# A change to a kernel

A Trainium2 kernel in raw Bass for eight cores. Each change is traced through the code before it is run; then its result is given, and at the end why.

## The inputs

From the reference program:

~~~python
D_MODEL = 1024
BATCH = 8
SEQ = 2048
DEPTH = 1
DEC_BATCH = 128
DEC_SEQ = 8
PAST_LEN = 16384
PAGE_SIZE = 128
RET_HEADS = 4
RET_DK = D_MODEL // RET_HEADS
RET_DV = D_MODEL // RET_HEADS
RET_WIDTH = RET_HEADS * RET_DV
RET_CHUNK = 128
ROPE_BASE = 10000.0
CONV_DIM = D_MODEL
CONV_WIDTH = 3
MEM_LEN = 256
MEM_HEADS = 4
MEM_HEAD_DIM = D_MODEL // MEM_HEADS
MEM_WIDTH = MEM_HEADS * MEM_HEAD_DIM
N_BRANCH = 3
EPS = 1e-6
IN_SIZES = (RET_HEADS * RET_DK, RET_HEADS * RET_DK, RET_WIDTH, RET_WIDTH,
            CONV_DIM, CONV_DIM, CONV_DIM, CONV_DIM,
            MEM_WIDTH, MEM_WIDTH, N_BRANCH * D_MODEL)
IN_TOTAL = sum(IN_SIZES)
kernel_name = 'hybrid_retention_shortconv_memxattn_step'
def setup_inputs(seed: int = 0) -> dict:
    key = jax.random.key(seed)
    ks = jax.random.split(key, 24)
    f32 = jnp.float32
    nrm = lambda k, s, sc: jax.random.normal(k, s, f32) * sc
    return {
        'x_prompt': nrm(ks[0], (BATCH, SEQ, D_MODEL), 1.0),
        'x_sample': nrm(ks[1], (DEC_BATCH, DEC_SEQ, D_MODEL), 1.0),
        'state_ret': nrm(ks[2], (DEPTH, DEC_BATCH, RET_HEADS, RET_DK, RET_DV), 0.5),
        'state_conv': nrm(ks[3], (DEPTH, DEC_BATCH, CONV_WIDTH - 1, CONV_DIM), 1.0),
        'cache_mem_k': nrm(ks[4], (DEPTH, DEC_BATCH, MEM_LEN, MEM_HEADS, MEM_HEAD_DIM), 1.0),
        'cache_mem_v': nrm(ks[5], (DEPTH, DEC_BATCH, MEM_LEN, MEM_HEADS, MEM_HEAD_DIM), 1.0),
        'mem_prompt': nrm(ks[6], (BATCH, MEM_LEN, D_MODEL), 1.0),
        'norm_g': 1.0 + nrm(ks[7], (DEPTH, D_MODEL), 0.02),
        'w_in': nrm(ks[8], (DEPTH, D_MODEL, IN_TOTAL), D_MODEL ** -0.5),
        'b_gate': nrm(ks[9], (DEPTH, N_BRANCH * D_MODEL), 0.02),
        'ret_norm_g': 1.0 + nrm(ks[10], (DEPTH, RET_HEADS, RET_DV), 0.02),
        'conv_w': nrm(ks[11], (DEPTH, CONV_WIDTH, CONV_DIM), CONV_WIDTH ** -0.5),
        'conv_b': nrm(ks[12], (DEPTH, CONV_DIM), 0.02),
        'w_ret_o': nrm(ks[13], (DEPTH, RET_WIDTH, D_MODEL), RET_WIDTH ** -0.5),
        'w_conv_o': nrm(ks[14], (DEPTH, CONV_DIM, D_MODEL), CONV_DIM ** -0.5),
        'w_mem_o': nrm(ks[15], (DEPTH, MEM_WIDTH, D_MODEL), MEM_WIDTH ** -0.5),
        'w_out': nrm(ks[16], (DEPTH, D_MODEL, D_MODEL), D_MODEL ** -0.5),
        'mem_norm_g': 1.0 + nrm(ks[17], (DEPTH, D_MODEL), 0.02),
        'w_mem_kv': nrm(ks[18], (DEPTH, D_MODEL, 2 * MEM_WIDTH), D_MODEL ** -0.5),
        'final_norm_g': 1.0 + nrm(ks[19], (D_MODEL,), 0.02),
    }
~~~

## The kernel

This version passes the check below. Parts that the changes do not touch are left out, as marked.

~~~python
import contextlib
import numpy as np
import concourse.bass as bass
import concourse.mybir as mybir
from concourse.bass_utils import run_bass_kernel_spmd
F32 = mybir.dt.float32
BF16 = mybir.dt.bfloat16
AF = mybir.ActivationFunctionType
ALU = mybir.AluOpType
AX = mybir.AxisListType
NCORES = 8
D = 1024
LP = 2048
NB = 16
LS = 8
NS = NB * LS
NT = LP + NS
NTILE = NT // 128
PAST = 16384
EPS = 1e-6
# ... lines 21 to 23 left out
class Tally:
# ... lines 25 to 35 left out
    def up(self, *key):
        return self._count(1, key)
    def dma(self, *key):
        return self._count(16, key)
    def at(self, *key):
        return self.sem, self.numbers[key] if self.final else self.numbers.get(key, 1)
    def end(self):
        return self.sem, max(self.numbers.values(), default=1)
def _consts():
# ... lines 45 to 56 left out
    epsC = EPS * np.exp(-2.0 * lg64[None, :] * (j[:, None] + 1.0))
# ... lines 58 to 111 left out
def _program(numbers, final):
# ... lines 113 to 130 left out
    yp = dout("yp", [LP, D]); ys = dout("ys", [NS, D])
# ... lines 132 to 134 left out
    with contextlib.ExitStack() as es:
        def sb(name, shape, dt=F32):
            return es.enter_context(nc.sbuf_tensor(name, list(shape), dt))
        def tally(name, beside=None):
            sem = None if beside else es.enter_context(nc.semaphore(name))
            return Tally(sem, numbers.setdefault(name, {}), final, beside)
# ... lines 141 to 148 left out
        epsb = sb("epsb", [128, 2])
        svec = sb("svec", [128, 64]); hbg = sb("hbg", [128, 24])
        ssb = sb("ssb", [128, 64])
# ... lines 152 to 156 left out
        def F(off, n, parts=128):
            return work[0:parts, off:off + n]
        def H(off, n, parts=128):
            return work[0:parts, off:off + n // 2].bitcast(BF16)
        c_in = tally("c_in"); svec_mm = tally("svec_mm"); gx_mm = tally("gx_mm"); dve_const = tally("dve_const"); pool_const = tally("pool_const")
        g_in = tally("g_in")
        w_in = [tally("w_in%d" % i) for i in range(NSLOT)]
        x_in = [tally("x_in%d" % i) for i in range(6)]
        x_sq = tally("x_sq"); x_var = tally("x_var"); x_rstd = tally("x_rstd", x_var); x_norm = tally("x_norm")
        x_tr = tally("x_tr"); x_lo = tally("x_lo"); x_hi = tally("x_hi")
        sc_in = tally("sc_in"); sc_mm = tally("sc_mm"); sc_out = tally("sc_out")
        cv_mm = tally("cv_mm"); cu_out = tally("cu_out"); pre_out = tally("pre_out"); cv_out = tally("cv_out")
        halo = tally("halo"); tap1 = tally("tap1"); tap2 = tally("tap2", tap1); silu_out = tally("silu_out")
        cb_out = tally("cb_out"); ob_cv = tally("ob_cv"); tail_mm = tally("tail_mm"); tail_out = tally("tail_out")
        tail_in = tally("tail_in"); o_nc = tally("o_nc")
        m_in = [tally("m_in%d" % i) for i in range(2)]; m_sq = tally("m_sq", x_sq); m_var = tally("m_var", x_var); m_rstd = tally("m_rstd", x_var)
        m_norm = tally("m_norm", x_norm); m_tr = tally("m_tr"); m_out = tally("m_out", x_norm)
        kv_mm = tally("kv_mm"); kv_sb = tally("kv_sb"); kv_stg = tally("kv_stg")
        o_kv = [tally("o_kv%d" % i) for i in range(2)]
        y_mm = tally("y_mm"); gl_mm = tally("gl_mm"); gl_out = tally("gl_out"); y_out = tally("y_out"); merged = tally("merged")
        ring_in = [tally("ring_in%d" % i) for i in range(4)]
        mz = tally("mz")
        mq_mm = tally("mq_mm"); mq_out = tally("mq_out"); mg_mm = tally("mg_mm"); mg_th = tally("mg_th"); mg_out = tally("mg_out")
        sq_mm = tally("sq_mm"); sq_out = tally("sq_out"); sg_mm = tally("sg_mm"); sg_th = tally("sg_th")
        sc_sum = tally("sc_sum"); s_max = tally("s_max"); sgs_out = tally("sgs_out", s_max); s_exp = tally("s_exp"); s_rec = tally("s_rec", s_max); s_p = tally("s_p", s_max)
        sp_tr = tally("sp_tr"); sp_out = tally("sp_out", s_max); so_out = tally("so_out", s_max); sf_tr = tally("sf_tr"); sf_out = tally("sf_out")
        at_mm = tally("at_mm"); at_max = tally("at_max"); at_exp = tally("at_exp"); at_rec = tally("at_rec", at_max); at_p = tally("at_p", at_max)
        pt_tr = tally("pt_tr"); pt_out = tally("pt_out"); av_mm = tally("av_mm"); av_out = tally("av_out")
        hc_in = tally("hc_in"); mask_in = tally("mask_in"); masks_in = tally("masks_in")
        cs_in = [tally("cs_in%d" % i) for i in range(2)]
        ss_in = [tally("ss_in%d" % i) for i in range(6)]; o_nrs = [tally("o_nrs%d" % i) for i in range(6)]
        r_mm = tally("r_mm"); r_prod = tally("r_prod"); r_rot = tally("r_rot");
        vg_mm = tally("vg_mm"); v_out = tally("v_out"); rg_silu = tally("rg_silu")
        kt_tr = tally("kt_tr"); kt_out = tally("kt_out"); rs_mm = tally("rs_mm"); rs_out = tally("rs_out")
        o_mm = tally("o_mm"); st_mm = tally("st_mm"); st_out = tally("st_out"); st_bf = tally("st_bf"); o_nrp = tally("o_nrp")
        o_sq = tally("o_sq"); o_var = tally("o_var"); o_rstd = tally("o_rstd", o_var); o_norm = tally("o_norm")
        ot_tr = tally("ot_tr"); ot_out = tally("ot_out")
        sr_mm = tally("sr_mm"); sr_prod = tally("sr_prod"); sr_rot = tally("sr_rot"); sv_mm = tally("sv_mm"); sg_out = tally("sg_out", rg_silu)
        rss_mm = tally("rss_mm"); rss_out = tally("rss_out"); qs_out = tally("qs_out", rss_out); kts_tr = tally("kts_tr"); kts_out = tally("kts_out")
        kd_out = tally("kd_out"); ss_bf = tally("ss_bf"); sx_mm = tally("sx_mm"); sk_mm = tally("sk_mm"); ss_new = tally("ss_new")
# ... lines 197 to 203 stand in the diff
        hb = [early[:, 12288 + i * 1024:12288 + (i + 1) * 1024] for i in range(4)]
        t_cu = [F(i * 512, 512) for i in range(2)]
        t_cv = [F(1024 + i * 512, 512) for i in range(3)]
        t_th = [F(2560 + i * 512, 512) for i in range(3)]
        pre = [F(4096 + i * 516, 514) for i in range(4)]
        preS = [F(6160 + i * 160, 160).rearrange("p (b r) -> p b r", r=10) for i in range(2)]
        scT = F(6480, 256).rearrange("p (c r) -> p c r", c=8)
        tl = F(6736, 272).rearrange("p (c r) -> p c r", c=8)
        memx = [F(7008 + i * 1024, 1024) for i in range(2)]
        memb = [H(9056 + i * 512, 1024) for i in range(2)]
        sctm = F(10080, 1024, 32)
        svt = F(11104, 128, 64)
        xjunk = H(11360, 1024)
        grow = F(12000, 1024, 1); onef = F(13024, 128, 1)
        tst = F(12000, 1024, 34)
        memT = H(13024, 2048).rearrange("p (k m) -> p k m", k=8)
        KT = H(14048, 2048).rearrange("p (k m) -> p k m", k=8)
        Vp = H(15072, 2048).rearrange("p (t d) -> p t d", t=2)
        stg = [F(4096 + i * 512, 512) for i in range(2)]
        t_gl = [F(i * 512, 512) for i in range(4)]
        t_gl2 = [F(11776 + i * 512, 512) for i in range(4)]
        t_y2 = [gaux[:, i * 512:(i + 1) * 512] for i in range(2)]
        mq = [H(i * 512, 1024) for i in range(2)]
        mp = [H(1024 + i * 512, 1024) for i in range(2)]
        mpt = [H(2048 + i * 512, 1024) for i in range(2)]
        mg = [F(3072 + i * 512, 512) for i in range(4)]
        qms = H(5120, 1024); pms = H(10752, 1024)
        kvf = [H(6144 + i * 1024, 2048) for i in range(4)]
        kvr = [v.rearrange("p (j c m) -> p j c m", j=4, c=2) for v in kvf]
        gs = [F(10240, 256), F(11296, 256)]; Ps = H(10496, 256); osb = H(10624, 256)
        nmx = [F(11264 + i * 8, 4) for i in range(2)]
        rdx = [F(11268 + i * 8, 4) for i in range(2)]
        nm_s = F(11280, 1); rd_s = F(11281, 1)
        tmp = [F(i * 512, 512) for i in range(4)]
        rq = [H(2048, 1024), H(3072, 1024)]; rk = H(2560, 1024)
        vtm = H(3584, 1024).rearrange("p (c e) -> p c e", c=4)
        kdt = H(4096, 1024).rearrange("p (x e) -> p x e", x=8)
        onb = H(4608, 1024).rearrange("p (c e) -> p c e", c=4)
        stm = H(5120, 512)
        gate = [F(5376 + i * 256, 256) for i in range(5)]
# ... lines 244 to 259 left out
        fx = [F(2048 + i * 1024, 1024) for i in range(6)]
        fsq = [H(8192, 1024), H(11008, 1024)]
        wo = [H(11776 + i * 2048, 4096).rearrange("p (k n) -> p k n", k=8) for i in range(2)]
        gfin = F(15872, 1024)
# ... lines 264 to 696 left out
        def pe_last(pe):
# ... lines 698 to 726 left out
            for t in range(10, NTILE):
                pe_final(pe, t)
        def pe_final(pe, t):
# ... lines 730 to 736 left out
            for j in range(2):
                if t >= 2:
                    pe.wait_ge(*f_add.at(t - 2, j))
                mm8(pe, bank[4 + 2 * (t % 2) + j][:], lambda k: mgd[:, k, t * 128:(t + 1) * 128], lambda k: wo[j][:, k, :]).then_inc(*f_mm.up(t, j))
        def wait_wo(pe, j):
            pe.wait_ge(*wo_in.at(1))
        def scalar(act):
# ... lines 744 to 749 left out
            for i, (c, g) in enumerate(items):
# ... lines 751 to 755 left out
                if g == 1 and 2 <= c < 4:
                    t = c - 2
                    act.wait_ge(*m_in[t].at(t))
                    act.activation(out=memb[t], in_=memx[t], func=AF.Square, scale=1.0 / 32, accum_out=ssb[:, 16 + t:17 + t]).then_inc(*m_sq.up(t))
# ... lines 760 to 769 left out
                act.activation(out=v3(t_cv[i % 3][:, 0:n]), in_=cur, func=AF.Identity, bias=cbias[:, c:c + 1], scale=cw[:, 2, c:c + 1]).then_inc(*cv_out.up(i))
# ... lines 771 to 780 left out
        def act_xsq(act, t):
            act.wait_ge(*x_in[t % 6].at(t))
            if t > 0:
                act.wait_ge(*x_sq.at(t - 1))
            if t >= 6:
                act.wait_ge(*x_var.at(t - 6))
            act.activation(out=xjunk, in_=xbuf[t % 6], func=AF.Square, scale=1.0 / 32, accum_out=ssb[:, t % 6:t % 6 + 1]).then_inc(*x_sq.up(t))
        def act_xstat(act, i):
            for t in (2 * i + 6, 2 * i + 7):
                if t < NTILE:
# ... lines 791 to 808 left out
        def act_pgroup(act, b, q):
# ... lines 810 to 815 left out
            act.activation(out=t[:, 0:n], in_=pbank(b, q, 1)[:, 0:n], func=AF.Tanh, bias=hbg[:, col:col + 1], scale=0.5).then_inc(*gl_out.up(b, q))
        def act_mq(act, i):
            for d in range(2):
# ... lines 819 to 821 left out
                act.activation(out=mq[i % 2][:, d * 512:d * 512 + 512], in_=bank[mnum['q', (i, d)] % 2][:], func=AF.Copy, scale=1.0 / 16).then_inc(*mq_out.up(i, d))
        def act_mg(act, i, e):
# ... lines 824 to 828 left out
            act.activation(out=mg[(i % 2) * 2 + e], in_=bank[mnum['g', (i, e)] % 2][:], func=AF.Tanh, scale=0.5).then_inc(*mg_th.up(i, e))
        def act_msq(act, h):
# ... lines 831 to 834 left out
            for d in range(2):
                ins = act.activation(out=diag(qms, d), in_=four(bank[mnum['sq', (h,)] % 2][:, d * 128:d * 128 + 128]), func=AF.Copy, scale=1.0 / 16)
# ... lines 837 to 840 left out
            act.activation(out=gs[h % 2], in_=bank[mnum['sg', (h,)] % 2][:, 0:256], func=AF.Tanh, scale=0.5).then_inc(*sg_th.up(h))
        def act_mem(act):
# ... lines 843 to 847 left out
            for i in range(16):
# ... lines 849 to 851 left out
                for c in range(4):
# ... lines 853 to 856 left out
                    act.activation(out=mp[i % 2][:, c * 256:(c + 1) * 256], in_=bank[2 + c // 2][:, (c % 2) * 256:(c % 2) * 256 + 256], func=AF.Exp,
                                   bias=nmx[i % 2][:, c:c + 1], scale=1.0, accum_out=rdx[i % 2][:, c:c + 1]).then_inc(*at_exp.up(i, c))
                if i < 15:
                    act_mq(act, i + 1)
                    act_mg(act, i + 1, 0)
                    if g == 2:
                        act.wait_ge(*s_max.at(h))
                        act.activation(out=Ps, in_=bank[7][:, 0:256], func=AF.Exp, bias=nm_s, scale=1.0, accum_out=rd_s).then_inc(*s_exp.up(h))
# ... lines 865 to 887 left out
        def act_squares(act, s):
            for c in range(4):
# ... lines 890 to 892 left out
                act.activation(out=scr[c % 2], in_=bank[4 + c // 2][:, (c % 2) * 256:(c % 2) * 256 + 256], func=AF.Square, scale=1.0 / 16,
                               accum_out=o_stat[s % 2][:, c:c + 1]).then_inc(*o_sq.up(s, c))
        def act_vg(act, s, c):
# ... lines 896 to 899 left out
            act.activation(out=vtm[:, c, :], in_=bank[c][:, 0:256], func=AF.Copy, scale=kdecC[:, s // 4:s // 4 + 1]).then_inc(*v_out.up(s, c))
# ... lines 901 to 906 left out
        def act_ot(act, s):
            h, g = s // 4, s % 4
            act.wait_ge(*ot_tr.at(s))
            for e in range(2):
                act.activation(out=ob[:, h * 2 + e, sl(g)], in_=bankh[7][:, e * 512:(e + 1) * 512], func=AF.Copy, scale=gretT[:, h * 2 + e:h * 2 + e + 1]).then_inc(*ot_out.up(s, e))
        def act_ssq(act, h):
# ... lines 913 to 917 left out
            for e in range(2):
                act.activation(out=sxq[:, e * 128:(e + 1) * 128], in_=bank[6][:, e * 128:(e + 1) * 128], func=AF.Square, scale=1.0 / 16).then_inc(*sx_sq.up(h, e))
        def act_sroot(act, h):
# ... lines 921 to 923 left out
            act.activation(out=srs, in_=bank[6][:, 256:384], func=AF.Sqrt, bias=epsb[:, 0:1], scale=1.0).then_inc(*sx_root.up(h))
# ... lines 925 to 950 left out
                    act_squares(act, s - 1)
                    act_sample(act, 4 * s - 3)
                act_vg(act, s, 0)
                if s > 0:
                    act_sample(act, 4 * s - 2)
                act_vg(act, s, 1)
                if s > 0:
                    act_sample(act, 4 * s - 1)
                act_vg(act, s, 2)
                act_kt(act, s)
                act_vg(act, s, 3)
                if g == 0:
                    act_svg(act, h)
                if s > 0:
                    act_ot(act, s - 1)
        def act_last(act):
            act_state(act, 15, 0)
            act_state(act, 15, 1)
            act_sample(act, 60)
            for g in range(5):
                n = width(g)
                for c in range(8):
                    q = g * 8 + c
                    act.wait_ge(*gl_mm.at(0, q))
                    if q >= 4:
                        act.wait_ge(*y_out.at(0, q - 4))
                    elif q == 0:
                        act.wait_ge(*r_rot.at(15, 1, 1))
                    act.activation(out=u_gl[q % 4][:, 0:n], in_=bank[2 * (q % 2) + 1][:, 0:n], func=AF.Tanh, bias=hbg[:, c:c + 1], scale=0.5).then_inc(*gl_out.up(0, q))
                    if g == 0:
                        if c == 0:
                            act_state(act, 15, 2)
                        if c < 3:
                            act_sample(act, 61 + c)
                        if c == 2:
                            act_squares(act, 15)
                        if c == 6:
                            act_ot(act, 15)
                            act_ssq(act, 3)
                        if c == 7:
# ... lines 991 to 998 stand in the diff
                act.wait_ge(*f_sq.at(t - 2))
            elif t == 0:
                act.wait_ge(*rs_out.at(15))
                act.wait_ge(*o_mm.at(15, 1))
            act.activation(out=fsq[t % 2], in_=fx[t % 6], func=AF.Square, scale=1.0 / 32, accum_out=ssb[:, 24 + t % 6:25 + t % 6]).then_inc(*f_sq.up(t))
        def vector(dve):
            dve.wait_ge(*c_in.at('ident'))
            dve.tensor_copy(out=idb[:], in_=idf[:]).then_inc(*dve_const.up('idb'))
            dve.wait_ge(*svec_mm.at())
            dve.tensor_copy(out=svec[:], in_=bank[0][:, 0:64]).then_inc(*dve_const.up('svec0'))
            dve.wait_ge(*dve_const.at('svec0'))
            dve.tensor_scalar(out=hbg[:], in0=bg, scalar1=0.5, scalar2=None, op0=ALU.mult).then_inc(*dve_const.up('svec'))
            dve.wait_ge(*gx_mm.at())
            for j in range(2):
                ins = dve.tensor_copy(out=gaux[:, j * 512:(j + 1) * 512], in_=bank[1 + j][:])
            ins.then_inc(*dve_const.up('gain'))
            dve.wait_ge(*dve_const.at('gain'))
            dve_xnorm(dve, 0)
            dve_xnorm(dve, 1)
            dve_xnorm(dve, 2)
            dve_xhi(dve, 1)
            dve_xnorm(dve, 3)
            dve_xhi(dve, 3)
            for i, (c, g) in enumerate(items):
                n = width(g)
                def v3(a):
                    return a if g < 4 else a.rearrange("p (b t) -> p b t", t=8)
                if g < 4:
                    p = pre[i % 4]
                    cur, m1, m2 = p[:, 2:514], p[:, 1:513], p[:, 0:512]
                else:
                    p = preS[c % 2]
                    cur, m1, m2 = p[:, :, 2:10], p[:, :, 1:9], p[:, :, 0:8]
                q = 4 * i
                tc = t_cv[i % 3][:, 0:n]
                if 0 < i < 7:
                    dve_xnorm(dve, 2 * i + 4)
                if 0 < i < 6:
                    dve_xnorm(dve, 2 * i + 5)
                dve.wait_ge(*cv_mm.at(i, 1))
# ... lines 1039 to 1047 left out
                dve.tensor_tensor(out=cur, in0=v3(bank[(q + 1) % 6][:, 0:n]), in1=v3(t_cu[i % 2][:, 0:n]), op=ALU.mult).then_inc(*pre_out.up(i))
# ... lines 1049 to 1054 left out
                if g == 2 and 2 <= c < 4:
# ... lines 1056 to 1058 left out
                    dve.scalar_tensor_tensor(out=memb[t], in0=memx[t], scalar=ssb[:, 16 + t:17 + t], in1=gaux[:], op0=ALU.mult, op1=ALU.mult).then_inc(*m_norm.up(t))
                dve.wait_ge(*cv_out.at(i))
                dve.wait_ge(*halo.at(i))
                dve.scalar_tensor_tensor(out=v3(tc), in0=m1, scalar=cw[:, 1, c:c + 1], in1=v3(tc), op0=ALU.mult, op1=ALU.add).then_inc(*tap1.up(i))
# ... lines 1063 to 1069 left out
                dve.scalar_tensor_tensor(out=v3(tc), in0=m2, scalar=cw[:, 0, c:c + 1], in1=v3(tc), op0=ALU.mult, op1=ALU.add).then_inc(*tap2.up(i))
                dve.wait_ge(*tap2.at(i))
                dve.wait_ge(*cv_mm.at(i, 2))
                dve.tensor_tensor(out=tc, in0=bank[(q + 2) % 6][:, 0:n], in1=tc, op=ALU.mult).then_inc(*cb_out.up(i))
# ... lines 1074 to 1078 left out
        def dve_xnorm(dve, t):
# ... lines 1080 to 1082 left out
            dve.scalar_tensor_tensor(out=hb[t % 4], in0=xbuf[t % 6], scalar=ssb[:, t % 6:t % 6 + 1], in1=gaux[:], op0=ALU.mult, op1=ALU.mult).then_inc(*x_norm.up(t))
# ... lines 1084 to 1102 left out
        def dve_pgroup(dve, b, q):
# ... lines 1104 to 1108 left out
            if b == 1:
                dve.scalar_tensor_tensor(out=mgd[:, c, sl(g)], in0=t_gl[q % 4][:, 0:n], scalar=1.0, in1=y, op0=ALU.add, op1=ALU.mult).then_inc(*y_out.up(b, q))
            else:
                if q >= 2:
                    dve.wait_ge(*merged.at(b, q - 2))
                dve.scalar_tensor_tensor(out=t_y2[q % 2][:, 0:n], in0=t_gl2[q % 4][:, 0:n], scalar=1.0, in1=y, op0=ALU.add, op1=ALU.mult).then_inc(*y_out.up(b, q))
        def dve_mg(dve, i, e):
            t = mg[(i % 2) * 2 + e]
            dve.wait_ge(*mg_th.at(i, e))
            dve.scalar_tensor_tensor(out=t, in0=t, scalar=1.0, in1=bank[mnum['g', (i, e)] % 2][:], op0=ALU.add, op1=ALU.mult).then_inc(*mg_out.up(i, e))
        def dve_msg(dve, h):
            dve.wait_ge(*sg_th.at(h))
            dve.scalar_tensor_tensor(out=gs[h % 2], in0=gs[h % 2], scalar=1.0, in1=bank[mnum['sg', (h,)] % 2][:, 0:256], op0=ALU.add, op1=ALU.mult).then_inc(*sgs_out.up(h))
        def dve_mem(dve):
# ... lines 1123 to 1125 left out
            for i in range(16):
# ... lines 1127 to 1135 left out
                dve.reciprocal(out=rdx[i % 2], in_=rdx[i % 2]).then_inc(*at_rec.up(i))
                dve.wait_ge(*at_rec.at(i))
                for c in range(4):
                    dve.tensor_scalar(out=P[:, c * 256:(c + 1) * 256], in0=P[:, c * 256:(c + 1) * 256], scalar1=rdx[i % 2][:, c:c + 1], scalar2=0.5,
                                      op0=ALU.mult, op1=ALU.mult).then_inc(*at_p.up(i, c))
# ... lines 1141 to 1153 left out
                if g == 2:
                    dve.wait_ge(*s_exp.at(h))
                    dve.reciprocal(out=rd_s, in_=rd_s).then_inc(*s_rec.up(h))
                    dve.wait_ge(*s_rec.at(h))
                    dve.tensor_scalar(out=Ps, in0=Ps, scalar1=rd_s, scalar2=0.5, op0=ALU.mult, op1=ALU.mult).then_inc(*s_p.up(h))
                if g == 3:
# ... lines 1160 to 1163 left out
                    dve.tensor_tensor(out=osb, in0=bank[7][:, 0:256], in1=gs[h % 2], op=ALU.mult).then_inc(*so_out.up(h))
                for e in range(2):
# ... lines 1166 to 1169 left out
                    dve.tensor_tensor(out=ob[:, h * 2 + e, sl(g)], in0=bank[4 + e][:], in1=mg[(i % 2) * 2 + e], op=ALU.mult).then_inc(*av_out.up(i, e))
# ... lines 1171 to 1181 left out
        def dve_state(dve, s, c):
# ... lines 1183 to 1192 left out
            else:
                dve.wait_ge(*(st_out.at(s, c - 1) if c > 0 else st_out.at(s - 1, 3)))
                dve.scalar_tensor_tensor(out=S32[c % 2], in0=S32[1 - c % 2], scalar=CDC[h], in1=bank[4 + c % 2][:], op0=ALU.mult, op1=ALU.add).then_inc(*st_out.up(s, c))
        def dve_rot(dve, s, x):
# ... lines 1197 to 1205 left out
            dve.tensor_tensor(out=tmp[0], in0=p1, in1=cs, op=ALU.mult).then_inc(*r_prod.up(s, x, 0))
            dve.tensor_tensor(out=tmp[1], in0=p2, in1=sn, op=ALU.mult).then_inc(*r_prod.up(s, x, 1))
            dve.tensor_tensor(out=tmp[2], in0=p1, in1=sn, op=ALU.mult).then_inc(*r_prod.up(s, x, 2))
            dve.tensor_tensor(out=tmp[3], in0=p2, in1=cs, op=ALU.mult).then_inc(*r_prod.up(s, x, 3))
        def dve_srot(dve, h):
# ... lines 1211 to 1216 left out
            for i, (d, tab) in enumerate(((0, cs), (1, sn), (0, sn), (1, cs))):
                dve.tensor_tensor(out=tmp[i][:, 0:256].rearrange("p (x t) -> p x t", x=2), in0=b4[:, :, d, :], in1=tab, op=ALU.mult).then_inc(*sr_prod.up(h, i))
        def dve_sscore(dve, h):
# ... lines 1220 to 1224 left out
            dve.tensor_tensor(out=stmS, in0=bank[6][:, 384:512], in1=maskSf, op=ALU.mult).then_inc(*rss_out.up(h))
            for d in range(2):
                ins = dve.tensor_tensor(out=rqdS[:, d * 128:(d + 1) * 128].rearrange("p (b t) -> p b t", t=8), in0=rS[:, d, 0, :].rearrange("p (b t) -> p b t", t=8),
                                        in1=qdecS[:, h, :].unsqueeze(1).to_broadcast([128, NB, 8]), op=ALU.mult)
            ins.then_inc(*qs_out.up(h))
        def dve_snorm(dve, h):
            dve.wait_ge(*sx_root.at(h))
            dve.reciprocal(out=srs, in_=srs).then_inc(*sx_rstd.up(h))
# ... lines 1233 to 1235 left out
            for e in range(2):
                dve.scalar_tensor_tensor(out=snorm[:, e * 128:(e + 1) * 128], in0=bank[6][:, e * 128:(e + 1) * 128], scalar=gretT[:, h * 2 + e:h * 2 + e + 1],
                                         in1=srs, op0=ALU.mult, op1=ALU.mult).then_inc(*sx_norm.up(h, e))
        def dve_norm(dve, s):
# ... lines 1240 to 1242 left out
            for c in range(4):
                ins = dve.scalar_tensor_tensor(out=onb[:, c, :], in0=bank[4 + c // 2][:, (c % 2) * 256:(c % 2) * 256 + 256], scalar=o_rs[s % 2][:, c:c + 1],
                                               in1=gate[(4 * s + c) % 5], op0=ALU.mult, op1=ALU.mult)
            ins.then_inc(*o_norm.up(s))
        def dve_sample(dve, n):
            dve.wait_ge(*sk_mm.at(n))
            dve.scalar_tensor_tensor(out=Ss32[n % 6], in0=Ss32[n % 6], scalar=CDS[n // 16], in1=bank[7][:], op0=ALU.mult, op1=ALU.add).then_inc(*ss_new.up(n))
        def dve_ret(dve):
            for s in range(16):
# ... lines 1252 to 1258 left out
                        dve_snorm(dve, h - 1)
                dve_rot(dve, s, 1)
                if s > 0:
                    dve_sample(dve, 4 * s - 4)
                    dve_norm(dve, s - 1)
                    dve_sample(dve, 4 * s - 3)
                if g == 0:
                    dve_srot(dve, h)
                if s > 0:
                    dve_sample(dve, 4 * s - 2)
                    dve_sample(dve, 4 * s - 1)
                dve.wait_ge(*rs_mm.at(s))
                if g == 0:
                    dve.wait_ge(*mask_in.at(h))
                dve.tensor_tensor(out=stm.rearrange("p (c t) -> p c t", c=4), in0=bank[5][:].rearrange("p (c t) -> p c t", c=4),
                                  in1=maskC[h % 2].unsqueeze(1).to_broadcast([128, 4, 128]), op=ALU.mult).then_inc(*rs_out.up(s))
                dve_state(dve, s, 0)
                dve_state(dve, s, 1)
                if g == 0:
                    dve_sscore(dve, h)
        def dve_last(dve):
            for g in range(5):
                n = width(g)
                for c in range(8):
                    q = g * 8 + c
                    dve.wait_ge(*gl_out.at(0, q))
                    if q >= 4:
                        dve.wait_ge(*merged.at(0, q - 4))
                    dve.scalar_tensor_tensor(out=u_y[q % 4][:, 0:n], in0=u_gl[q % 4][:, 0:n], scalar=1.0, in1=bank[2 * (q % 2)][:, 0:n],
                                             op0=ALU.add, op1=ALU.mult).then_inc(*y_out.up(0, q))
                    if g == 0:
                        if c < 2:
                            dve_state(dve, 15, 2 + c)
                        if c < 4:
                            dve_sample(dve, 60 + c)
                        if c == 3:
                            dve_norm(dve, 15)
                        if c == 7:
                            dve_snorm(dve, 3)
                    elif c % 2 and g < 4 and 4 * g + c // 2 >= 6:
# ... lines 1299 to 1308 stand in the diff
            if t > 0:
                dve_fnorm(dve, t - 1)
        def dve_fnorm(dve, t):
            s = ssb[:, 24 + t % 6:25 + t % 6]
            dve.wait_ge(*f_rstd.at(t))
            if t == 0:
                dve.wait_ge(*g_in.at('final'))
            dve.scalar_tensor_tensor(out=fx[t % 6], in0=fx[t % 6], scalar=s, in1=gfin, op0=ALU.mult, op1=ALU.mult).then_inc(*f_out.up(t))
        def w_load(pool, i):
            if i >= NBLK:
                return
            if i >= NSLOT:
                pool.wait_ge(*w_last(i - NSLOT))
            pool.dma_start(out=wsl[i % NSLOT][:].rearrange("p k n -> p (k n)"), in_=wb[i]).then_inc(*w_in[i % NSLOT].dma(i))
        def w_last(i):
            if i < W_P1:
                return cv_mm.at(inum[i, 4], 3)
            if i < W_MEM:
                j = (i - W_P1) // 2
                return gl_mm.at(1, j * 10 + 9) if (i - W_P1) % 2 == 0 else kv_mm.at(j * 2 + 1)
            if i < W_P2:
                h = i - W_MEM
                return mg_mm.at(4 * h + 3, 1)
            if i < W_RET:
                return gl_mm.at(2, (i - W_P2) * 10 + 9)
            if i < W_P0:
                s = (i - W_RET) // 2 * 4 + 3
                return r_mm.at(s, 1) if (i - W_RET) % 2 == 0 else vg_mm.at(s, 3)
            assert False
        def ring_fill(pool, G):
            if G >= 32:
                return
            if G >= 4:
                pool.wait_ge(*sc_sum.at((G - 4) // 8, (G - 4) % 8))
            h, L = G // 8, G % 8
            pool.dma_start(out=kvf[G % 4], in_=(cmk if L < 4 else cmv)[h, L % 4]).then_inc(*ring_in[G % 4].dma(G))
        def gpsimd(pool):
            pool.memset(ones[:], 1.0)
            pool.memset(mhalf[:], -0.5)
            pool.memset(onef, 1.0)
            pool.memset(epsb[:], EPS).then_inc(*pool_const.up())
# ... lines 1350 to 1354 left out
            for i, (c, g) in enumerate(items):
# ... lines 1356 to 1374 left out
                for t in (2 * i + 6, 2 * i + 7) if i else (4, 5, 6, 7):
                    if t < NTILE:
                        pool_xrstd(pool, t)
                if g == 1 and 2 <= c < 4:
                    t = c - 2
                    s = ssb[:, 16 + t:17 + t]
                    pool.wait_ge(*m_sq.at(t))
                    pool.tensor_scalar(out=s, in0=s, scalar1=EPS, scalar2=None, op0=ALU.add).then_inc(*m_var.up(t))
# ... lines 1383 to 1394 left out
                pool.tensor_tensor(out=ob[:, c, sl(g)], in0=t_cv[i % 3][:, 0:n], in1=t_th[i % 3][:, 0:n], op=ALU.mult).then_inc(*ob_cv.up(i))
# ... lines 1396 to 1406 left out
            for i in range(16):
                h, g = i // 4, i % 4
                if i == 15:
                    ring_fill(pool, h * 8 + 6 + 4)
                    ring_fill(pool, h * 8 + 7 + 4)
                    continue
# ... lines 1413 to 1419 left out
        def pool_xrstd(pool, t):
            s = ssb[:, t % 6:t % 6 + 1]
            pool.wait_ge(*x_sq.at(t))
            pool.tensor_scalar(out=s, in0=s, scalar1=EPS, scalar2=None, op0=ALU.add).then_inc(*x_var.up(t))
            pool.wait_ge(*x_var.at(t))
            pool.tensor_tensor(out=s, in0=s, in1=mhalf[:, 0:1], op=ALU.pow).then_inc(*x_rstd.up(t))
        def pool_project(pool, w0):
            b = 2
            for j in range(4):
                for c in range(2):
                    for g in range(5):
# ... lines 1431 to 1434 left out
                        pool.tensor_tensor(out=m, in0=t_y2[q % 2][:, 0:n], in1=m, op=ALU.add).then_inc(*merged.up(b, q))
                w_load(pool, w0 + j + NSLOT)
        def pool_rot(pool, s, x):
# ... lines 1438 to 1447 left out
            pool.tensor_tensor(out=dst[:, 512:1024], in0=tmp[2], in1=tmp[3], op=ALU.add).then_inc(*r_rot.up(s, x, 1))
        def pool_rstd(pool, s):
            pool.wait_ge(*o_sq.at(s, 3))
            pool.tensor_tensor(out=o_rs[s % 2], in0=o_stat[s % 2], in1=epsC[:, s // 4:s // 4 + 1].to_broadcast([128, 4]), op=ALU.add).then_inc(*o_var.up(s))
            pool.wait_ge(*o_var.at(s))
            pool.tensor_tensor(out=o_rs[s % 2], in0=o_rs[s % 2], in1=mhalf[:, 0:4], op=ALU.pow).then_inc(*o_rstd.up(s))
        def pool_frstd(pool, t):
            s = ssb[:, 24 + t % 6:25 + t % 6]
            pool.wait_ge(*f_sq.at(t))
            pool.tensor_scalar(out=s, in0=s, scalar1=EPS, scalar2=None, op0=ALU.add).then_inc(*f_var.up(t))
            pool.wait_ge(*f_var.at(t))
            pool.tensor_tensor(out=s, in0=s, in1=mhalf[:, 0:1], op=ALU.pow).then_inc(*f_rstd.up(t))
        def pool_kdm(pool, m):
# ... lines 1461 to 1467 left out
            pool.tensor_tensor(out=kdmall, in0=ktS.unsqueeze(1).to_broadcast([128, 4, 256]),
                               in1=rmd[:, 4 * m:4 * m + 4].unsqueeze(2).to_broadcast([128, 4, 256]), op=ALU.mult).then_inc(*kd_out.up(m))
        def pool_srot(pool, h):
# ... lines 1471 to 1473 left out
            for d in range(2):
                pool.wait_ge(*sr_prod.at(h, 2 * d + 1))
                pool.tensor_tensor(out=rS[:, d, :, :].rearrange("p x t -> p (x t)"), in0=tmp[2 * d][:, 0:256], in1=tmp[2 * d + 1][:, 0:256],
                                   op=ALU.add if d else ALU.subtract).then_inc(*sr_rot.up(h, d))
        def pool_sob(pool, h):
            for e in range(2):
                pool.wait_ge(*sx_norm.at(h, e))
                pool.tensor_tensor(out=ob[:, h * 2 + e, LP:NT], in0=snorm[:, e * 128:(e + 1) * 128], in1=sgate[h % 2][:, e * 128:(e + 1) * 128],
                                   op=ALU.mult).then_inc(*sx_ob.up(h, e))
        def pool_ret(pool):
            for s in range(16):
                h, g = s // 4, s % 4
                if s > 0 and g != 1:
                    pool_kdm(pool, s - 1)
                pool_rot(pool, s, 0)
                if g == 1:
                    pool_kdm(pool, s - 1)
                if s > 0:
                    pool_rstd(pool, s - 1)
                pool_rot(pool, s, 1)
                if g == 1 and h > 0:
                    pool_sob(pool, h - 1)
                if g == 0:
                    pool_srot(pool, h)
                if h > 0 and g in (1, 2):
                    w_load(pool, W_RET + 2 * h - 3 + g + NSLOT)
        def pool_last(pool):
            pool_kdm(pool, 15)
            w_load(pool, W_RET + 6 + NSLOT)
            w_load(pool, W_RET + 7 + NSLOT)
            for g in range(5):
                n = width(g)
                for c in range(8):
                    q = g * 8 + c
                    m = mgd[:, c, sl(g)]
                    pool.wait_ge(*y_out.at(0, q))
                    pool.tensor_tensor(out=m, in0=u_y[q % 4][:, 0:n], in1=m, op=ALU.add).then_inc(*merged.up(0, q))
                    if g == 0 and c == 4:
                        for j in range(2):
                            pool.wait_ge(*sx_mm.at(63))
                            if j == 0:
                                pool.wait_ge(*ss_new.at(63))
                                for i in range(6):
                                    pool.wait_ge(*o_nrs[i].end())
                            pool.dma_start(out=wo[j].rearrange("p k n -> p (k n)"), in_=wb[W_OUT + j]).then_inc(*wo_in.dma(j))
                    if g == 0 and c == 3:
                        pool_rstd(pool, 15)
                    if g == 0 and c == 7:
# ... lines 1522 to 1528 stand in the diff
            sp.dma_start(out=svt[0:24, :], in_=b_gate.rearrange("(j p) -> j p", p=128)).then_inc(*c_in.dma('bg'))
            sp.dma_start(out=svt[24:32, :], in_=conv_b.rearrange("(c p) -> c p", p=128)).then_inc(*c_in.dma('cb'))
            sp.dma_start(out=svt[32:40, :], in_=ret_norm_g.rearrange("(c p) -> c p", p=128)).then_inc(*c_in.dma('rg'))
            sp.dma_start(out=svt[40:64, :], in_=conv_w.rearrange("t (c p) -> (t c) p", p=128)).then_inc(*c_in.dma('cw'))
            sp.dma_start(out=idf[:], in_=c_ident).then_inc(*c_in.dma('ident'))
            sp.dma_start(out=grow, in_=norm_g.rearrange("(o d) -> o d", o=1)).then_inc(*g_in.dma('x'))
            for t in range(NTILE):
                if t >= 6:
                    sp.wait_ge(*x_norm.at(t - 6))
                elif t == 4:
                    sp.wait_ge(*w_in[0].at(0))
                sp.dma_start(out=xbuf[t % 6], in_=xtile_src(t)).then_inc(*x_in[t % 6].dma(t))
                if t == 8:
                    sp.dma_start(out=sctm, in_=sconv).then_inc(*sc_in.dma())
            sp.wait_ge(*x_norm.at(NTILE - 1))
            sp.dma_start(out=gaux[:], in_=mem_norm_g.partition_broadcast(128)).then_inc(*g_in.dma('mem'))
            for t in range(2):
                sp.dma_start(out=memx[t], in_=memp[t * 128:(t + 1) * 128, :]).then_inc(*m_in[t].dma(t))
            sp.wait_ge(*tail_out.at(0))
            sp.wait_ge(*tail_out.at(1))
            sp.dma_start(out=ncp, in_=tst[0:2, :]).then_inc(*o_nc.dma('p'))
            sp.dma_start(out=ncs, in_=tst[2:34, :]).then_inc(*o_nc.dma('s'))
            for n in range(8):
                j, x = n // 2, n % 2
                sp.wait_ge(*kv_stg.at(n))
                if j < 2:
                    ch = j * 4 + x * 2
                    sp.dma_start(out=nmk[ch * 128:(ch + 2) * 128, :].rearrange("(c p) m -> p c m", p=128),
                                 in_=stg[x].rearrange("p (c m) -> p c m", c=2)).then_inc(*o_kv[x].dma(n))
                else:
                    sp.dma_start(out=nmv[x * 128:(x + 1) * 128, (j - 2) * 512:(j - 1) * 512], in_=stg[x]).then_inc(*o_kv[x].dma(n))
            sp.wait_ge(*av_out.at(15, 1))
            sp.wait_ge(*sf_out.at(3))
            sp.wait_ge(*sc_sum.at(3, 7))
            cos_sin(sp, 0)
            sp.dma_start(out=csS[:, 0:128], in_=c_cos[:, LP:NT]).then_inc(*hc_in.dma('cos'))
            sp.dma_start(out=csS[:, 128:256], in_=c_sin[:, LP:NT]).then_inc(*hc_in.dma('sin'))
            sp.dma_start(out=rmd, in_=c_rmd).then_inc(*hc_in.dma('rmd'))
            sp.dma_start(out=epsC, in_=c_epsC).then_inc(*hc_in.dma('eps'))
            sp.dma_start(out=kdecC, in_=c_kdecC).then_inc(*hc_in.dma())
            head_tables(sp, 0)
            sp.wait_ge(*y_out.at(2, 39))
            for n in range(4):
                ss_load(sp, n)
            for s in range(17):
                h, g = s // 4, s % 4
                if s < 15:
                    cos_sin(sp, s + 1)
                if g == 0 and s > 0:
                    sp.wait_ge(*st_out.at(s - 1, 3))
                    sp.dma_start(out=nrp[h - 1], in_=S32[1]).then_inc(*o_nrp.dma(h - 1))
                if g == 2 and h < 3:
                    head_tables(sp, h + 1)
                if s > 0:
                    for n in range(4 * s - 4, 4 * s):
                        sp.wait_ge(*ss_new.at(n))
                        sp.dma_start(out=nrs[n % 16, n // 16], in_=Ss32[n % 6]).then_inc(*o_nrs[n % 6].dma(n))
                        ss_load(sp, n + 4)
            sp.wait_ge(*o_norm.at(15))
            sp.wait_ge(*ot_tr.at(15))
            sp.wait_ge(*o_nrp.at(3))
            for t in range(6):
# ... lines 1591 to 1598 stand in the diff
            sp.wait_ge(*o_nc.end())
            sp.wait_ge(*o_kv[0].end())
            sp.wait_ge(*o_kv[1].end())
            sp.wait_ge(*o_nrp.end())
            for i in range(6):
                sp.wait_ge(*o_nrs[i].end())
            for i in range(6):
                sp.wait_ge(*o_x[i].end())
        def head_tables(sp, h):
            if h > 1:
                sp.wait_ge(*rs_out.at(4 * h - 5))
            sp.dma_start(out=maskC[h % 2], in_=c_maskC[h]).then_inc(*mask_in.dma(h))
            if h > 0:
                sp.wait_ge(*rss_out.at(h - 1))
            sp.dma_start(out=maskSf, in_=c_maskSf[h]).then_inc(*masks_in.dma(h))
        def cos_sin(sp, s):
            if s >= 2:
                sp.wait_ge(*r_prod.at(s - 2, 1, 3))
            sp.dma_start(out=csb[s % 2][:, 0:512], in_=c_cos[:, sl(s % 4)]).then_inc(*cs_in[s % 2].dma(s, 'cos'))
            sp.dma_start(out=csb[s % 2][:, 512:1024], in_=c_sin[:, sl(s % 4)]).then_inc(*cs_in[s % 2].dma(s))
        def ss_load(sp, n):
            if n >= 64:
                return
            if n >= 6:
                sp.wait_ge(*o_nrs[n % 6].at(n - 6))
            sp.dma_start(out=Ss32[n % 6], in_=sret[n % 16, n // 16]).then_inc(*ss_in[n % 6].dma(n))
        block = es.enter_context(nc.Block())
        block.tensor(tensor)
        block.scalar(scalar)
        block.vector(vector)
        block.gpsimd(gpsimd)
        block.sync(sync)
    return nc, consts
_CACHE = {}
def kernel(x_prompt, x_sample, state_ret, state_conv, cache_mem_k, cache_mem_v, mem_prompt,
           norm_g, w_in, b_gate, ret_norm_g, conv_w, conv_b, w_ret_o, w_conv_o, w_mem_o,
           w_out, mem_norm_g, w_mem_kv, final_norm_g):
    f = lambda a: np.ascontiguousarray(np.asarray(a, dtype=np.float32))
    if 'nc' not in _CACHE:
        _CACHE['nc'] = build_nc()
    nc, consts = _CACHE['nc']
    shared = {
        "norm_g": f(norm_g).reshape(D), "b_gate": f(b_gate).reshape(3072),
# ... lines 1642 to 1666 left out
    y_prompt = np.stack([R[c]["yp"] for c in range(NCORES)], 0).reshape(8, LP, D)
    y_sample = np.concatenate([R[c]["ys"].reshape(NB, LS, D) for c in range(NCORES)], 0)
# ... lines 1669 to 1676 left out
~~~

## The check

Each version is built for the chip and then run in the instruction-level simulator with its race detector on. The run must end, and the outputs must be finite and agree with the reference within bounds. A version can fail by a data race, a semaphore race, a deadlock, NaN or inf, wrong values, a read of memory that it has not written, or a refusal by the build. The simulator fills memory that was never written with NaN and refuses most reads of bytes that still belong to an earlier tile. The race detector takes semaphore waits and drains, with what follows from them, as order. Queue order serves between TensorE's matmuls and transposes, except in the row-tile case below; on another engine it does not order a compute instruction's write after an earlier compute instruction's read, whatever the distance. It also counts as data races, when nothing orders them, two engines on one PSUM bank and 32-partition quadrant, reads included; two matmuls from different row tiles of one tiling mode into one bank and quadrant; and two Pool instructions in which different Q7 cores both read or both write the same 16 partitions, the cores being counted from each operand's start partition. A wait on an engine's compute instruction covers its earlier compute instructions. Most reads of SBUF or PSUM bytes last written under another tensor's name are refused, padding included.

## Change 1, to the kernel above

~~~diff
--- before.py
+++ after.py
@@ -197,7 +197,7 @@
         sx_sq = tally("sx_sq"); sx_ss = tally("sx_ss"); sx_root = tally("sx_root", sx_sq); sx_rstd = tally("sx_rstd"); sx_norm = tally("sx_norm", sx_rstd); sx_ob = tally("sx_ob")
         f_in = [tally("f_in%d" % i, x_in[i]) for i in range(6)]
         f_mm = tally("f_mm"); f_add = tally("f_add"); f_sq = tally("f_sq", x_sq); f_var = tally("f_var", o_rstd); f_rstd = tally("f_rstd", o_rstd)
-        f_out = tally("f_out", f_add); wo_in = tally("wo_in")
+        f_out = tally("f_out", f_add); z_sq = tally("z_sq", x_sq); z_var = tally("z_var", f_add); z_root = tally("z_root", x_sq); z_rstd = tally("z_rstd", f_add); wo_in = tally("wo_in")
         o_x = [tally("o_x%d" % i) for i in range(6)]
         early = mgd[:].rearrange("p k t -> p (k t)")
         xbuf = [early[:, i * 2048:(i + 1) * 2048].bitcast(F32) for i in range(6)]
@@ -991,8 +991,22 @@
                             act_sroot(act, 3)
                     elif c % 2 and g < 4 and 4 * g + c // 2 >= 6:
                         act_final(act, 4 * g + c // 2 - 6)
-            for t in range(10, NTILE):
+            act.activation(out=ssb[:, 36:37], in_=epsb[:, 0:1], func=AF.Sqrt)
+            for t in range(10, NTILE - 1):
                 act_final(act, t)
+            act_flast(act)
+        def act_flast(act):
+            t = NTILE - 1
+            act.wait_ge(*f_sq.at(t - 2))
+            for j in range(2):
+                act.wait_ge(*f_add.at(t, j))
+                act.activation(out=fsq[t % 2][:, j * 512:(j + 1) * 512], in_=fx[t % 6][:, j * 512:(j + 1) * 512], func=AF.Square, scale=1.0 / 32,
+                               accum_out=ssb[:, 32 + j:33 + j]).then_inc(*z_sq.up(j))
+            act.wait_ge(*z_sq.at(1))
+            act.wait_ge(*z_var.at())
+            act.activation(out=ssb[:, 34:35], in_=ssb[:, 33:34], func=AF.Sqrt, bias=ssb[:, 32:33], scale=1.0).then_inc(*z_root.up())
+            act.wait_ge(*f_out.at(t, 1))
+            act.dma_start(out=ys[:, 512:1024], in_=fx[t % 6][:, 512:1024]).then_inc(*o_x[t % 6].dma(t, 1))
         def act_final(act, t):
             act.wait_ge(*f_add.at(t, 1))
             if t >= 2:
@@ -1299,10 +1313,21 @@
                         dve_final(dve, 4 * g + c // 2 - 6)
             for t in range(10, NTILE):
                 dve_final(dve, t)
-            dve_fnorm(dve, NTILE - 1)
+            dve_flast(dve)
+        def dve_flast(dve):
+            t = NTILE - 1
+            dve.wait_ge(*z_root.at())
+            dve.reciprocal(out=ssb[:, 35:36], in_=ssb[:, 34:35]).then_inc(*z_rstd.up())
+            dve.wait_ge(*z_rstd.at())
+            for j in range(2):
+                xh = fx[t % 6][:, j * 512:(j + 1) * 512]
+                dve.scalar_tensor_tensor(out=xh, in0=xh, scalar=ssb[:, 35:36], in1=gfin[:, j * 512:(j + 1) * 512], op0=ALU.mult, op1=ALU.mult).then_inc(*f_out.up(t, j))
         def dve_final(dve, t):
             dve.wait_ge(*f_in[t % 6].at(t))
             for j in range(2):
+                if t == NTILE - 1 and j == 1:
+                    dve.wait_ge(*z_sq.at(0))
+                    dve.tensor_scalar(out=ssb[:, 32:33], in0=ssb[:, 32:33], scalar1=EPS, scalar2=None, op0=ALU.add).then_inc(*z_var.up())
                 xh = fx[t % 6][:, j * 512:(j + 1) * 512]
                 dve.wait_ge(*f_mm.at(t, j))
                 dve.scalar_tensor_tensor(out=xh, in0=bank[4 + 2 * (t % 2) + j][:], scalar=0.5, in1=xh, op0=ALU.mult, op1=ALU.add).then_inc(*f_add.up(t, j))
@@ -1522,7 +1547,7 @@
                         pool_sob(pool, 3)
                     if g > 0 and c % 2 and g < 4 and 4 * g + c // 2 >= 6:
                         pool_frstd(pool, 4 * g + c // 2 - 6)
-            for t in range(10, NTILE):
+            for t in range(10, NTILE - 1):
                 pool_frstd(pool, t)
         def sync(sp):
             sp.dma_start(out=qdecS[:].rearrange("p h i -> p (h i)"), in_=c_qdecS.rearrange("h i -> (h i)").partition_broadcast(128)).then_inc(*c_in.dma('qdecS'))
@@ -1591,8 +1616,12 @@
                 sp.dma_start(out=fx[t], in_=xtile_src(t)).then_inc(*f_in[t].dma(t))
             sp.dma_start(out=gfin, in_=final_norm_g.partition_broadcast(128)).then_inc(*g_in.dma('final'))
             for t in range(NTILE):
+                if t == NTILE - 1:
+                    sp.wait_ge(*f_out.at(t, 0))
+                    sp.dma_start(out=ys[:, 0:512], in_=fx[t % 6][:, 0:512]).then_inc(*o_x[t % 6].dma(t, 0))
+                    continue
                 sp.wait_ge(*f_out.at(t))
-                sp.dma_start(out=yp[t * 128:(t + 1) * 128, :] if t < 16 else ys, in_=fx[t % 6]).then_inc(*o_x[t % 6].dma(t))
+                sp.dma_start(out=yp[t * 128:(t + 1) * 128, :], in_=fx[t % 6]).then_inc(*o_x[t % 6].dma(t))
                 if t >= 2 and t + 4 < NTILE:
                     sp.wait_ge(*o_x[(t - 2) % 6].at(t - 2))
                     sp.dma_start(out=fx[(t + 4) % 6], in_=xtile_src(t + 4)).then_inc(*f_in[(t + 4) % 6].dma(t + 4))
~~~

### Trace

1. The diff, hunk by hunk.
   - Names: `z_sq` and `z_root` sit beside `x_sq`; `z_var` and `z_rstd` sit beside `f_add`.
   - ACT: a Sqrt into `ssb[:, 36:37]`; `act_final` stops at tile 15; `act_flast` squares tile 16 in two halves into `ssb` columns 32 and 33, takes the root into column 34, and sends `ys[:, 512:1024]` on ACT's queue, counted as `o_x[4].dma(16, 1)`.
   - DVE: `dve_flast` writes the reciprocal to column 35 and normalises two halves, `f_out.up(16, 0)` and `f_out.up(16, 1)`; `dve_final` adds EPS to column 32 before half 1 of tile 16.
   - Pool: `pool_frstd` stops at tile 15.
   - SP: tile 16 sends only `ys[:, 0:512]`, counted as `o_x[4].dma(16, 0)`; tiles 0 to 15 go to `yp`.

2. Columns of `ssb`. It has 64 columns. The printed uses are 0 to 5, 16 and 17, and 24 to 29, so 32 to 36 are free among them. Each is written before it is read: 32 and 33 by `accum_out`, 34 by the Sqrt, 35 by the reciprocal. Column 36 is never read. The early Sqrt reads `epsb[:, 0:1]`, which the Pool memset fills and which `act_sroot` already reads earlier on ACT. No fault here.

3. Values. Scale 1/32 squared is 1/1024, so column 32 holds the first half's share of the mean square and column 33 the second's. With EPS added to column 32, `bias=ssb[:, 32:33]` on `in_=ssb[:, 33:34]` gives sqrt(mean + EPS), and the reciprocal is the wanted factor. The Trainium skill's ScalarE page allows a [128,1] pointer bias and states func(scale * in + bias). The values are right.

4. Tile 16's order. Can ACT and DVE wait on each other? DVE does half 0, `f_add.up(16, 0)`, then waits `z_sq.at(0)`. ACT reaches half 0 after `f_sq.at(14)` and `f_add.at(16, 0)`, neither of which needs half 1. DVE then increments `z_var`, adds half 1, and runs `dve_fnorm(dve, 15)`, which needs `f_rstd(15)` from Pool, which needs `f_sq(15)`, issued by ACT before `act_flast`. ACT waits `z_sq.at(1)` and `z_var.at()` before the root; DVE waits `z_root`. This chain has no cycle.

5. Memory in that chain. `fsq[0]` was last written for tile 14 and `f_sq.at(14)` covers it. DVE's in-place write of `fx[4]` follows `z_root`, which follows both squares. Both output DMAs wait for their own half's `f_out`. The output halves of `ys` do not overlap. All closed.

6. Shared semaphores. `z_sq` and `z_root` are raised by ACT, as are `x_sq`, `m_sq` and `f_sq`. `z_var`, `z_rstd` and `f_out` are raised by DVE, as is `f_add`. The traced order within each of those engines is its run order, so the thresholds follow the machine. The remaining tally touched is `o_x[4]`, now raised from two queues.

7. How does a tally number its increments? `up` and `dma` call `self._count(1, key)` and `self._count(16, key)`; `at` returns `self.numbers[key]`; `end` takes the maximum of the numbers. The body of `_count` is among the lines left out. But neither call passes an engine or a place in time, only a size and a key, so the number available to a key is the running total when the call is traced. The printed tallies before the change agree: each is raised by one engine where its increments are printed.

8. The trace order is at the end of the program: `block.tensor(tensor)`, `block.scalar(scalar)`, `block.vector(vector)`, `block.gpsimd(gpsimd)`, `block.sync(sync)`. ACT is traced before SP. Keys of `o_x[4]` before the change, all from SP: tile 4 is 16, tile 10 is 32, tile 16 is 48. After it, ACT's `o_x[t % 6].dma(t, 1)` with t = 16 is counted first: key (16, 1) is 16, then SP gives (4) 32, (10) 48, (16, 0) 64.

9. Run of SP's final loop with these numbers.
   - t = 2: `o_x[0].at(0)` is 16; slot 0 has no second engine, so it is met and tile 6 is loaded.
   - t = 4: `fx[4]` goes out and `o_x[4]` rises to 16 on completion; then the wait on `o_x[2].at(2)`, 16, is met.
   - t = 6: tile 6 goes out, then `sp.wait_ge(*o_x[(t - 2) % 6].at(t - 2))` is `o_x[4].at(4)`, now 32. Only tile 4's output has raised the semaphore, so it stands at 16.

10. Can anything else raise `o_x[4]` while SP stands there? Tile 10's and tile 16's SP outputs lie behind this wait. ACT's DMA lies behind `f_out.at(16, 1)`, which needs tile 16's `f_in`, a load that SP issues at t = 12. `dve_final(dve, 10)` waits `f_in[4].at(10)`, a load directly after the stuck wait. So DVE stops at tile 10, PE and ACT stop behind it, and ACT's DMA is never reached. The two passes with `final` settle forward references only; the second pass still asks 32.

11. The end waits. `o_x[4].end()` is 64, which would equal the total of four DMAs, but SP never gets that far. With running totals no schedule passes t = 6.

12. Weighing. The arithmetic, columns, memory order and new ACT-DVE handshake hold. The fault is the ACT increment on `o_x[4]`, numbered ahead of SP's and run after them: SP would wait for 32 with 16 reachable. The one reservation is the unprinted body of `_count`. The forecast is a deadlock, certain on every schedule.

Verdict before the run: it deadlocks (chance of passing: 8 in 100).

### Result

The version deadlocked.

~~~text
DeadlockException: Deadlock detected!
simulate(): machine quiescent with 5 timeline(s) still parked — deadlock:
  Core 0: ACT waits for DVE, DVE waits for SP, SP waits for ACT.
  Core 0: ACT is stuck at I-10800 (EventSemaphore, just before kernel.py:1017): f_add (Sem233) is 29 and must be >= 31. DVE I-13200 (TensorScalarPtr, kernel.py:1333) would add 1, but comes 2 instructions after I-13198, where DVE is stuck; 24 more instructions would add to it.
  Core 0: DVE is stuck at I-13198 (EventSemaphore, just before kernel.py:1333): x_in4 (Sem114) is 64 and must be >= 80. SP I-14695 (DMACopy, kernel.py:1627) would add 16, but comes 1 instruction after I-14694, where SP is stuck; 1 more instruction would add to it.
  Core 0: SP is stuck at I-14694 (EventSemaphore, just before kernel.py:1627): o_x4 (Sem239) is 16 and must be >= 32. ACT I-10827 (DMACopy, kernel.py:1009) would add 16, but comes 27 instructions after I-10800, where ACT is stuck; 2 more instructions would add to it.
  Core 0: PL is stuck at I-14249 (EventSemaphore, just before kernel.py:1482): x_sq (Sem116) is 29 and must be >= 30. ACT I-10802 (Activation, kernel.py:1017) would add 1, but comes 2 instructions after I-10800, where ACT is stuck; 8 more instructions would add to it.
  Core 0: PE is stuck at I-8582 (EventSemaphore, just before kernel.py:279): f_add (Sem233) is 29 and must be >= 30. DVE I-13200 (TensorScalarPtr, kernel.py:1333) would add 1, but comes 2 instructions after I-13198, where DVE is stuck; 24 more instructions would add to it.
~~~

## Trying a fix

Steps 8 and 9 found it: SP's o_x4 (Sem239) is 16 and must be >= 32, because ACT's key (16, 1) took 16 and moved tile 4 to 32. ACT's output needs its own semaphore, with SP's final wait; no other printed tally has this slip.

~~~diff
--- before.py
+++ after.py
@@ -200,4 +200,5 @@
         f_out = tally("f_out", f_add); z_sq = tally("z_sq", x_sq); z_var = tally("z_var", f_add); z_root = tally("z_root", x_sq); z_rstd = tally("z_rstd", f_add); wo_in = tally("wo_in")
         o_x = [tally("o_x%d" % i) for i in range(6)]
+        o_yh = tally("o_yh")
         early = mgd[:].rearrange("p k t -> p (k t)")
         xbuf = [early[:, i * 2048:(i + 1) * 2048].bitcast(F32) for i in range(6)]
@@ -1007,5 +1008,5 @@
             act.activation(out=ssb[:, 34:35], in_=ssb[:, 33:34], func=AF.Sqrt, bias=ssb[:, 32:33], scale=1.0).then_inc(*z_root.up())
             act.wait_ge(*f_out.at(t, 1))
-            act.dma_start(out=ys[:, 512:1024], in_=fx[t % 6][:, 512:1024]).then_inc(*o_x[t % 6].dma(t, 1))
+            act.dma_start(out=ys[:, 512:1024], in_=fx[t % 6][:, 512:1024]).then_inc(*o_yh.dma())
         def act_final(act, t):
             act.wait_ge(*f_add.at(t, 1))
@@ -1634,4 +1635,5 @@
             for i in range(6):
                 sp.wait_ge(*o_x[i].end())
+            sp.wait_ge(*o_yh.end())
         def head_tables(sp, h):
             if h > 1:
~~~

With only SP raising o_x[4], tiles 4, 10 and 16 take 16, 32 and 48, so the wait at t = 6 asks 16 and the one at t = 12 asks 32. The new semaphore gets one increment of 16 and one final wait. The risks are one more semaphore beyond Sem239 and o_x5, within 256 if few are reserved, and a race in the tail of tile 16 that the deadlock hid. Both look small. Chance of passing: 88 in 100.

The patched version passed the check.

The run confirms that tile 4 back at 16 ends the deadlock and that nothing it hid fails the check; the patched version was not run on a chip. The patch cures the fault and gives up nothing of the change: ACT still sends its half of `ys`. It costs one more semaphore, `o_yh`. No run tested the added final wait `sp.wait_ge(*o_yh.end())` alone.

## Why change 1 failed

The rule that decides the case is the code's own: a tally numbers its increments in the order in which they are traced, and `block.scalar(scalar)` is traced before `block.sync(sync)`. `_count` is not printed, but the 32 that SP demanded confirms it. Before change 1 SP alone raised `o_x[4]`, so trace order and run order agreed. A chip would hang too (not run): the code lets nothing raise the semaphore past 16 before SP's wait.

The trace in hindsight. The forecast was right, by the real cause. Step 9 decided it, resting on the totals of step 8. Step 10's chain matches the message. Recounted, `f_add` at 29 is twenty half adds of tiles 0 to 9 plus nine `f_out` of tiles 0 to 8, so ACT's 31 is `f_add.at(10, 1)` and PE's 30 is `f_add.at(10, 0)`.

Steps 7 and 8, and step 10's remark on the second pass, leaned on the left-out body of `_count`; the demanded 32 settles that doubt. Steps 2 to 5, on the columns, the values and the handshake of tile 16, agree with the pass of the patched version, which keeps those lines.

To carry over. When a change adds an increment from a second engine to a shared tally whose thresholds are running totals in trace order, list the increments in trace order and in run order. Check that each wait's total can be reached without any increment that lies behind that wait, and that it cannot be reached before the increments that the wait is meant to cover.
